# A change to a kernel

A Trainium2 kernel in raw Bass. Each change is traced through the code before it is run; then its result is given, and at the end why.

## The inputs

From the reference program:

~~~python
D_MODEL = 1024
BATCH = 1
SEQ = 256
DEPTH = 2
DEC_BATCH = 8
DEC_SEQ = 1
PAST_LEN = 2048
PAGE_SIZE = 128
RWKV_HEADS = 8
RWKV_HEAD_DIM = 64
RWKV_WIDTH = RWKV_HEADS * RWKV_HEAD_DIM
DECAY_LORA = 64
ICLR_LORA = 64
GATE_LORA = 128
GN_EPS = 64e-5
MLA_HEADS = 8
QK_NOPE_DIM = 64
QK_ROPE_DIM = 32
V_HEAD_DIM = 64
MLA_WIDTH = MLA_HEADS * V_HEAD_DIM
Q_LORA = 256
KV_LORA = 128
ROPE_THETA = 10000.0
MLA_SCALE = (QK_NOPE_DIM + QK_ROPE_DIM) ** -0.5
Q_BLOCK = 128
RWKV_PROJ = 3 * RWKV_WIDTH + DECAY_LORA + ICLR_LORA + GATE_LORA
MLA_PROJ = Q_LORA + KV_LORA + QK_ROPE_DIM
IN_PROJ = RWKV_PROJ + MLA_PROJ
MIX_WIDTH = RWKV_WIDTH + MLA_WIDTH
N_MEM = 256
MEM_HEADS = 4
MEM_HEAD_DIM = D_MODEL // MEM_HEADS
D_FF = 2816
RMS_EPS = 1e-6
kernel_name = 'hymba_rwkv7_mla_macaron_step'
~~~

The reference program's inputs, by name, type and shape:

~~~text
x_prompt: float32 [1, 256, 1024]
x_sample: float32 [8, 1, 1024]
cache_ckv: float32 [2, 160, 128, 128]
cache_krope: float32 [2, 160, 128, 32]
state_wkv: float32 [2, 8, 8, 64, 64]
state_shift: float32 [2, 8, 1792]
cache_mem_k: float32 [2, 8, 256, 4, 256]
cache_mem_v: float32 [2, 8, 256, 4, 256]
page_table: int32 [8, 16]
mem_prompt: float32 [1, 256, 1024]
norm_ffn1: float32 [2, 1024]
ffn1_w_gate: float32 [2, 1024, 2816]
ffn1_w_up: float32 [2, 1024, 2816]
ffn1_w_down: float32 [2, 2816, 1024]
norm_mix: float32 [2, 1024]
w_in: float32 [2, 1024, 2208]
shift_mu: float32 [2, 1792]
rwkv_w0: float32 [2, 512]
rwkv_w_up: float32 [2, 64, 512]
rwkv_a0: float32 [2, 512]
rwkv_a_up: float32 [2, 64, 512]
rwkv_g_up: float32 [2, 128, 512]
rwkv_k_k: float32 [2, 512]
rwkv_k_a: float32 [2, 512]
rwkv_r_k: float32 [2, 8, 64]
rwkv_gn_w: float32 [2, 512]
rwkv_gn_b: float32 [2, 512]
mla_q_norm: float32 [2, 256]
mla_w_uq: float32 [2, 256, 768]
mla_kv_norm: float32 [2, 128]
mla_w_uk: float32 [2, 128, 8, 64]
mla_w_uv: float32 [2, 128, 8, 64]
w_out: float32 [2, 1024, 1024]
norm_cross: float32 [2, 1024]
norm_mem: float32 [2, 1024]
mem_w_q: float32 [2, 1024, 1024]
mem_w_k: float32 [2, 1024, 1024]
mem_w_v: float32 [2, 1024, 1024]
mem_w_o: float32 [2, 1024, 1024]
norm_ffn2: float32 [2, 1024]
ffn2_w_gate: float32 [2, 1024, 2816]
ffn2_w_up: float32 [2, 1024, 2816]
ffn2_w_down: float32 [2, 2816, 1024]
norm_final: float32 [1024]
~~~

## The kernel

This version passes the check below. Parts that the changes do not touch are left out, as marked.

~~~python
from contextlib import ExitStack
import numpy as np
import concourse.bass as bass
from concourse import mybir
ALU = mybir.AluOpType
ACT = mybir.ActivationFunctionType
AX = mybir.AxisListType
F32 = mybir.dt.float32
I32 = mybir.dt.int32
P = 128
DEPTH, D, SEQ, NS = 2, 1024, 256, 8
NT = SEQ + NS
KD = D // P
FF = 2816
KF = FF // P
H, HD = 8, 64
NJ = H // 2
RW = 14
NOPE, ROPE, CL = 64, 32, 128
QT = 2
# ... lines 21 to 26 left out
MH, MD, NM = 4, 256, 256
MLA_SCALE = (NOPE + ROPE) ** -0.5
MEM_SCALE = MD ** -0.5
RMS_EPS, GN_EPS = 1e-6, 64e-5
DECAY_C = float(np.exp(-0.5))
NEG = -1e30
VEC = {}
for _name, _tiles in (("ffn1", 8), ("mix", 8), ("cross", 8), ("ffn2", 8), ("mem", 8), ("mu", 14), ("w0", 4),
# ... lines 35 to 37 left out
NV = sum(t for _, t in VEC.values())
# ... lines 39 to 44 left out
SW = {}
for _name, _cols in (("uq_nope", QT * NJ * P), ("uq_rope", QT * 2 * P), ("uk", NJ * CL), ("uv", H * HD),
# ... lines 47 to 53 stand in the diff
    def __init__(self, name, sem, total, where, unit):
        self.name, self.sem, self.unit, self.where = name, sem, unit, where
        self.base, self.per = total
        self.count = {"before": 0, "layer": 0, "after": 0}
    def by(self, instruction, times=1):
        instruction.then_inc(self.sem, self.unit)
        self.count[self.where["phase"]] += times
# ... lines 61 to 63 left out
    def at(self, k):
        phase = self.where["phase"]
        if phase == "before":
            return self.sem, self.unit * k
        if phase == "after":
            return self.sem, self.unit * (self.base + DEPTH * self.per + k)
        return self.sem, self.where["layer"] * (self.unit * self.per) + (k + self.base) * self.unit
# ... lines 71 to 73 left out
    def by(self, instruction):
        self.shared.by(instruction)
        self.place = self.shared.count["layer"]
    def at(self, k):
        return self.shared.at(self.place)
MILESTONES = {
    "tensor_milestones": "ckv_turned qs_ready snew_ready sv_turned so_turned gn_mean bonus_ready gn_var "
                         "gate_up",
    "vector_milestones": "cq_ready ckv_ready kr_ready qs_out kk_raw logw_ready sv_ready state_ready so_ready so_out "
                         "z_cleared rkr_ready centred bonus_out rwkv_mixed memg_ready ms_less_max "
# ... lines 84 to 86 left out
MILESTONE_OF = {name: shared for shared, names in MILESTONES.items() for name in names.split()}
class Chain:
    def __init__(self, engine, done):
        self.engine, self.done = engine, done
    def __call__(self, instruction, signal=None):
        signal = signal or self.done
# ... lines 93 to 95 left out
class Region:
    def __init__(self, tensor, start, end):
        self.tensor, self.at, self.end = tensor, start, end
    def take(self, *dims, parts=P):
        n = int(np.prod(dims))
# ... lines 101 to 108 left out
def build(nc, t, totals):
# ... lines 110 to 112 left out
    def signal(name):
        if name in MILESTONE_OF:
            if name not in milestones:
                milestones[name] = Milestone(signal(MILESTONE_OF[name]), totals.get(name, 1))
            return milestones[name]
        if name not in signals:
            unit = 16 if "loaded" in name or "spread" in name or name == "stored" else 1
            signals[name] = Signal(name, ctx.enter_context(nc.semaphore(name)), totals.get(name, (0, 0)), where, unit)
        return signals[name]
    def sbuf(name, shape, dtype=F32):
        return ctx.enter_context(nc.sbuf_tensor(name, shape, dtype))
    with ctx:
        ctx.enter_context(nc.allow_non_contiguous_dma("small strided pieces"))
        bank = [ctx.enter_context(nc.psum_tensor(f"bank{i}", [P, 512], F32)) for i in range(8)]
        con = sbuf("con", [P, NC_])
        vectors = sbuf("vectors", [P, DEPTH * NV + KD])
        vec = sbuf("vec", [P, NV])
        ones = sbuf("ones", [P, P])
        xT = sbuf("xT", [P, KD, NT])
        hT = sbuf("hT", [P, KD, NT])
        sq = sbuf("sq", [P, KD, NT])
        rstd = sbuf("rstd", [P, NT])
        ring_a = sbuf("ring_a", [P, 2, 2, KD, P])
        ring_b = sbuf("ring_b", [P, 2, KF, P])
# ... lines 137 to 142 stand in the diff
        arena = sbuf("arena", [P, ARENA])
        vec_dram = nc.dram_tensor("sample_vectors", (6, NS, H * HD), F32, kind="Internal").ap()
# ... lines 145 to 149 left out
        def v(name, k=0):
            at, _ = VEC[name]
            return vec[:, at + k:at + k + 1]
        def sw(name, **dims):
            at, n = SW[name]
# ... lines 155 to 160 stand in the diff
        r = Region(arena, 0, ARENA)
        p = r.take(RW, NT)
# ... lines 163 to 227 left out
        S = r.take(32, HD)
# ... lines 229 to 243 left out
        mixT = hT
        r = Region(arena, 0, ARENA)
        memg = r.take(KD, NM)
        KT = r.take(KD, NM)
        V = r.take(2, D)
# ... lines 249 to 252 left out
        mem_k = r.take(2, KD * NM)
        mem_v = r.take(2, 2 * D)
        m_rows = r.take(NS, NM)
# ... lines 256 to 258 left out
        def mm(out, lhsT, rhs, start=True, stop=True):
            return nc.tensor.matmul(out, lhsT, rhs, start=start, stop=stop)
# ... lines 261 to 263 left out
        def wait_apart(engine, *waits):
            for s, value in waits:
                engine.wait_ge(s, value)
            if engine.engine in kept:
                engine.reg_alu(kept[engine.engine], kept[engine.engine], 16 * 3, ALU.bitwise_and)
# ... lines 269 to 275 left out
        def _(sp):
# ... lines 277 to 279 left out
            loaded.by(sp.dma_start(vectors[:], t["vectors"]))
            loaded.by(sp.dma_start(xT[:], t["x"]))
            def ffn(f, layer):
# ... lines 283 to 288 left out
                with sp.Fori(0, KD // 2) as i:
                    for u in range(2):
                        sp.wait_ge(*signal(f"down_used{u}").at(f * (KD // 2) + i))
# ... lines 292 to 299 stand in the diff
                for n in range(C_BLOCKS):
                    sp.wait_ge(*(used(n - C_SLOTS) if n >= C_SLOTS else signal("cross_ready").at(0)))
                    signal(f"block_loaded{n % C_SLOTS}").by(
                        sp.dma_start(ring_c[:, n % C_SLOTS], t["blocks"][layer, n]))
            where["phase"] = "layer"
            with sp.Fori(0, DEPTH) as layer:
                where["layer"] = layer
                ffn(0, layer)
                blocks(layer)
                ffn(1, layer)
        @block.gpsimd
        def _(pool):
            chain = Chain(pool, signal("pool_step"))
            stored = signal("stored")
# ... lines 314 to 324 left out
            with pool.Fori(0, DEPTH) as layer:
                where["layer"] = layer
                wait_apart(pool, signal("mix_added").at(0),
                           signal("cross_added").at(0))
# ... lines 329 to 335 left out
                stored.by(pool.dma_start(t["o_ckv"][layer], ckv))
                stored.by(pool.dma_start(t["o_krope"][layer], kr[0:ROPE, :]))
                wait_apart(pool, signal("shifted").at(RW))
                stored.by(pool.dma_start(t["o_shift"][layer], shift_out))
# ... lines 340 to 343 left out
                for b in range(3, NS):
# ... lines 345 to 352 left out
                    for n in range(6):
                        src = vec_dram[n].rearrange("b (h k) -> (b h) k", h=H)
                        src = src.rearrange("p (o k) -> p o k", o=1).broadcast_to([NS * H, 2, HD])
                        signal("svb_loaded").by(pool.dma_start(svb[:, n, :], src))
                    signal("svb_loaded").by(
                        pool.dma_start(svv, vec_dram[5].rearrange("b (g v) -> (b g) v", v=32)))
                wait_apart(pool, stored.at(3))
                wait_apart(pool, signal("state_ready").at(1))
                stored.by(pool.dma_start(t["o_wkv_s"][layer], S.rearrange("p a b -> p (a b)")))
# ... lines 362 to 366 left out
                wait_apart(pool, stored.at(4))
# ... lines 368 to 376 left out
                                c("lvl", LEVELS)[:, n:n + 1, :].broadcast_to([P, 4, P]), ALU.mult)
                            signal("level_ready").by(ins)
# ... lines 379 to 385 stand in the diff
                        wait_apart(pool, signal("mem_k_used").at(b - 1))
                    signal(f"mem_k_loaded{b % 2}").by(
# ... lines 388 to 396 left out
                wait_apart(pool, signal("kt_out").at(KD))
                stored.by(pool.dma_start(t["o_mem_k"][layer], KT))
# ... lines 399 to 401 left out
                stored.by(pool.dma_start(t["o_mem_v"][layer], V))
                for b in range(2, NS):
                    load_values(b)
                wait_apart(pool, stored.at(7))
            use_register(pool)
            where["phase"] = "after"
            wait_apart(pool, signal("final_ready").at(1))
            stored.by(pool.dma_start(t["y"], hT[:]))
# ... lines 410 to 428 stand in the diff
                        for k in range(KD):
                            last = mm(bank[2 + u][:, 0:NT], ring_a[:, u, 1, k, :], hT[:, k, :], k == 0, k == KD - 1)
                        signal(f"gu_used{u}").by(last, KF // 2)
                wait_apart(pe, *(signal(f"hidden_ready{u}").at((f + 1) * (KF // 2)) for u in range(2)))
                with pe.Fori(0, KD // 2) as i:
                    for u in range(2):
                        at = f * (KD // 2) + i
                        pe.wait_ge(*signal(f"down_loaded{u}").at(at + 1))
                        pe.wait_ge(*signal(f"ffn_added{u}").at(at))
                        for k in range(KF):
                            last = mm(bank[4 + u][:, 0:NT], ring_b[:, u, k, :], hidden[:, k, :], k == 0, k == KF - 1)
                        signal(f"down_used{u}").by(last, KD // 2)
# ... lines 441 to 461 stand in the diff
                            last = mm(bank[4][:, 0:NT], ones[:], sq[:, k, :], k == 0, k == QT - 1)
                        signal("mla_sum_ready").by(last)
                        signal("mla_sum_ready").by(mm(bank[5][:, 0:NT], ones[:], sq[:, QT, :]))
# ... lines 465 to 743 left out
            def chunk(T, cc):
# ... lines 745 to 756 left out
                for j in range(NJ):
                    cols = slice(j * P, j * P + P)
                    mm(bank[1][:, cols], tok[o0:o0 + CHUNK, 1, cols], U[o0:o0 + CHUNK, cols], True, False)
                    last = mm(bank[1][:, cols], tok[o0:o0 + CHUNK, 2, cols], tok[o0:o0 + CHUNK, 3, cols], False, True)
                signal("z_ready").by(last)
            def outputs(T):
                for j in range(NJ):
# ... lines 764 to 768 left out
                    for i in range(2):
                        h, m = 2 * j + i, NJ * i + j
                        part = out[HD * i:HD * i + HD, :]
                        nc.tensor.matmul(part, U[:, h * HD:h * HD + HD], MR_b[:, m, P:2 * P], start=False,
                                         stop=False, skip_group_check=True)
                        last = nc.tensor.matmul(part, tok[:, 3, h * HD:h * HD + HD], MR_k[:, m, P:2 * P],
                                                start=False, stop=True, skip_group_check=True)
                signal("rwkv_ready").by(last)
            def mix_out():
                pe.wait_ge(*signal("rwkv_mixed").at(1))
                for n in range(KD):
                    if n >= 4:
# ... lines 781 to 799 stand in the diff
                    wv = w.rearrange("p (k n) -> p k n", k=KD)
                    if n >= 2:
                        pe.wait_ge(*signal("v_out").at(n - 1))
                    for k in range(KD):
                        last = mm(bank[4 + T][:, 0:256], memg[:, k, T * P:T * P + P], wv[:, k, :], k == 0, k == KD - 1)
                    signal("v_ready").by(last)
# ... lines 806 to 809 left out
                    for h in range(MH):
                        out = bank[6 + b // 2 % 2][32 * h:32 * h + 32, (b % 2) * NM:(b % 2) * NM + NM]
# ... lines 812 to 818 left out
                def scores(u):
# ... lines 820 to 822 left out
                    for i in range(2):
                        for dt in range(2):
                            k = 2 * (2 * hp + i) + dt
                            last = mm(bank[4 + u % 2][:, i * NM:i * NM + NM], q[:, k, qt * P:qt * P + P], KT[:, k, :],
# ... lines 827 to 875 left out
                for n in range(KD):
                    if n >= 4:
                        pe.wait_ge(*signal("cross_added").at(n - 3))
                    project(C_O, n, n % 4, o, "cross_ready")
            where["phase"] = "before"
            pe.wait_ge(*signal("inputs_loaded").at(3))
            pe.wait_ge(*signal("ones_ready").at(1))
            keep_register(pe)
            for name in 'gu_used0 gu_used1 down_used0 down_used1 cross_ready'.split():
                signal(name).grant(pe)
# ... lines 886 to 903 stand in the diff
            def run(out, in_, func=ACT.Copy, done=None, **more):
                chain(nc.scalar.activation(out, in_, func, **more), signal(done) if done else None)
            def root(ap):
# ... lines 907 to 915 stand in the diff
                        at = f * (KF // 2) + i
                        act.wait_ge(*signal(f"gate_ready{u}").at(at + 1))
# ... lines 918 to 920 left out
            def mixing():
                dest = [cq[:, 0, :], cq[:, 1, :], ckv, kr_raw]
                for n in range(18):
                    act.wait_ge(*signal("proj_ready").at(n + 1))
# ... lines 925 to 927 left out
                    if n == 3:
                        run(sq[:, 0:QT, :].rearrange("p a b -> p (a b)"), cq.rearrange("p a b -> p (a b)"),
                            ACT.Square, "mla_sq_ready")
                        run(sq[:, QT, :], ckv, ACT.Square, "mla_sq_ready")
                    if n == 5:
                        root(rstd[:])
                        root(rstd[:])
# ... lines 935 to 956 left out
                def prepare_rwkv(s):
# ... lines 958 to 960 left out
                    if s == 1:
                        act.wait_ge(*signal("kk_raw").at(1))
                        run(w2.rearrange("p a b -> p (a b)"), kk.rearrange("p a b -> p (a b)"), ACT.Square,
# ... lines 964 to 1015 left out
            def rwkv():
                act.wait_ge(*signal("sample_out").at(NS))
                act.wait_ge(*signal("stored").at(3))
                for T in range(2):
                    act.wait_ge(*signal("decays").at(T + 1))
                    ts = slice(T * P, T * P + P)
                    run(dex, dex, ACT.Exp)
                    run(din, cum[:, :, ts], ACT.Exp)
                    run(dinv, cum[:, :, ts], ACT.Exp, "decays_ready", scale=-1.0)
# ... lines 1025 to 1047 left out
                run(e2.rearrange("p a b -> p (a b)"), oT_flat, ACT.Square, "gn_squared")
                root(e2.rearrange("p a b -> p (a b)"))
                act.wait_ge(*signal("gate_up").at(1))
                for j in range(NJ):
# ... lines 1052 to 1067 stand in the diff
                    act.wait_ge(*signal("mem_k_used").at(2 * n + 2))
                    run(rows(n), bank[6 + n % 2][:, 0:512], done="ms_rows")
# ... lines 1070 to 1093 left out
                for n in range(4):
                    act.wait_ge(*signal("mo_turned").at(n + 1))
                    for b in range(2):
                        run(o[:, :, SEQ + 2 * n + b].rearrange("p (h t) -> p t h", t=2),
                            bank[2 + n][:, 256 * b:256 * b + 256].rearrange("p (t h x) -> p t h x", t=2, h=MH)[:, :, :, 0],
# ... lines 1099 to 1127 stand in the diff
            def out_of(done):
                return signal(done) if done else None
            def tt(out, a, b, op, done=None):
                chain(nc.vector.tensor_tensor(out, a, b, op), out_of(done))
            def ts(out, a, s1, op0, s2=None, op1=None, done=None):
                if op1 is None:
                    chain(nc.vector.tensor_scalar(out, a, s1, None, op0), out_of(done))
                else:
                    chain(nc.vector.tensor_scalar(out, a, s1, s2, op0, op1), out_of(done))
# ... lines 1137 to 1142 left out
            def total(out, a, done=None):
                chain(nc.vector.tensor_reduce(out, a, AX.X, ALU.add), out_of(done))
            def clear(out, done=None):
                chain(nc.vector.memset(out, 0.0), out_of(done))
            def over(ap, *shape):
                return ap.rearrange("p (o n) -> p o n", o=1).broadcast_to(list(shape))
            def last_dim(ap, *shape):
                return ap.rearrange("p (n o) -> p n o", o=1).broadcast_to(list(shape))
            def flat(ap):
                return ap.rearrange("p a b -> p (a b)")
            def root_of_inverse(ap):
                k = signal("inverse_ready").count[where["phase"]] + 1
                chain(nc.vector.reciprocal(ap, ap), signal("inverse_ready"))
                dve.wait_ge(*signal("root_ready").at(k))
# ... lines 1157 to 1170 stand in the diff
                        dve.wait_ge(*signal(f"silu_ready{u}").at(at + 1))
                        dve.wait_ge(*signal(f"gu_used{u}").at(at + 1))
# ... lines 1173 to 1178 stand in the diff
                        dve.wait_ge(*signal(f"down_used{u}").at(at + 1))
                        signal(f"ffn_added{u}").by(
# ... lines 1181 to 1186 stand in the diff
                for u in range(2):
                    clear(ptmp[:, u, 0:1])
                clear(kr_group.rearrange("p a b -> p (a b)"))
                clear(qr_group.rearrange("p a b c -> p (a b c)"))
                dve.wait_ge(*signal("mla_sum_ready").at(1))
                inverse_rms(rstd[:], bank[4][:, 0:NT], QT * P, RMS_EPS)
                for k in range(QT):
                    stt(cq[:, k, :], cq[:, k, :], v("q_norm", k), rstd[:], ALU.mult, ALU.mult,
                        "cq_ready" if k else None)
                dve.wait_ge(*signal("mla_sum_ready").at(2))
                inverse_rms(rstd[:], bank[5][:, 0:NT], CL, RMS_EPS)
                stt(ckv, ckv, v("kv_norm"), rstd[:], ALU.mult, ALU.mult, "ckv_ready")
# ... lines 1199 to 1201 left out
                tt(kr, kr, diff, ALU.add, "kr_ready")
# ... lines 1203 to 1205 left out
                for n, j in enumerate([12, 13] + list(range(12))):
                    dve.wait_ge(*signal("proj_out").at(5 + n))
                    src = ptmp[:, n % 2, :]
                    tt(diff[:, 0:SEQ], src[:, 0:SEQ], src[:, 1:SEQ + 1], ALU.subtract)
                    tt(diff[:, SEQ:NT], shift0[:, j, :], src[:, SEQ + 1:NT + 1], ALU.subtract)
                    stt(p[:, j, :], diff, v("mu", j), src[:, 1:NT + 1], ALU.mult, ALU.add)
                    copy(shift_out[:, j, :], src[:, SEQ:NT + 1], "shifted")
                dve.wait_ge(*signal("ckv_turned").at(1))
                copy(ckv_tok.rearrange("p a b -> p (a b)"), bank[6][:, 0:256])
                for g in range(2):
# ... lines 1216 to 1218 left out
                    tt(qr[:, g, :], qr[:, g, :], diff, ALU.add, "qr_ready")
# ... lines 1220 to 1342 left out
            def rwkv():
                dve.wait_ge(*signal("omla_out").at(NJ))
                dve.wait_ge(*signal("stored").at(3))
# ... lines 1346 to 1348 left out
                for T in range(2):
                    cols = slice(T * P, T * P + P)
# ... lines 1351 to 1367 left out
                    for g in range(2):
# ... lines 1369 to 1372 left out
                        tt(X[:, hs, :], X[:, hs, :], over(ident, *four), ALU.add)
                        tt(XT[:, hs, :], MR_b[:, hs, 0:P], over(c("lvl")[:, 0:P], *four), ALU.mult)
                        tt(XT[:, hs, :], XT[:, hs, :], over(ident, *four), ALU.add, "x_out")
# ... lines 1376 to 1383 left out
                    for cc in range(2):
# ... lines 1385 to 1388 left out
                        tt(U[o0:o0 + CHUNK, :], bank[0][o0:o0 + CHUNK, 0:512], Y0[o0:o0 + CHUNK, :], ALU.add, "u_out")
                        dve.wait_ge(*signal("z_ready").at(n + 1))
                        tt(Z[:, (n + 1) % 3, :], Z[:, n % 3, :], bank[1][:, 0:512], ALU.add)
# ... lines 1392 to 1394 left out
                for j in range(NJ):
                    ts(e1[:, j, :], e1[:, j, :], v("r_k", j), ALU.mult, done="rkr_ready" if j == NJ - 1 else None)
                dve.wait_ge(*signal("gn_mean").at(1))
                for j in range(NJ):
                    stt(oT[:, j, :], bank[j][:, 0:NT], -1.0 / HD, oT[:, j, :], ALU.mult, ALU.add,
# ... lines 1400 to 1405 left out
                for j in range(NJ):
                    ts(e2[:, j, :], bank[j][:, 0:NT], 1.0 / HD, ALU.mult, GN_EPS, ALU.add)
                root_of_inverse(flat(e2))
                tt(flat(oT), flat(oT), flat(e2), ALU.mult)
                for j in range(NJ):
                    ts(oT[:, j, :], oT[:, j, :], v("gn_w", j), ALU.mult, v("gn_b", j), ALU.add)
# ... lines 1412 to 1424 stand in the diff
                def less_max(u):
                    ps = bank[4 + u % 2][:, 0:512].rearrange("p (h k) -> p h k", h=2)
# ... lines 1427 to 1429 left out
                    tt(pr, ps, last_dim(m_st[:, 6, 0:2], P, 2, NM), ALU.subtract, "m_less_max")
                less_max(0)
                for u in range(4):
# ... lines 1433 to 1438 left out
                    tt(pr, pr, last_dim(m_st[:, 7, 0:2], P, 2, NM), ALU.mult, "m_prob_ready")
                dve.wait_ge(*signal("ms_rows").at(4))
                largest(m_st[:, 0, :], m_rows)
                tt(m_rows, m_rows, last_dim(m_st[:, 0, :], P, NS, NM), ALU.subtract, "ms_less_max")
                dve.wait_ge(*signal("ms_exp_ready").at(1))
# ... lines 1444 to 1452 stand in the diff
            ts(rows_idx[:], rows_idx[:], PER, ALU.mult)
# ... lines 1454 to 1460 stand in the diff
                where["layer"] = layer
                copy(vec[:], vectors[:, bass.ds(layer * NV, NV)])
                norm(1, lambda k: v("ffn1", k), xT, hT, "h_ready")
                ffn(0)
                norm(2, lambda k: v("mix", k), xT, hT, "h_ready")
                mixing()
                ts(rows_idx[:], rows_idx[:], t["cache_ckv"].shape[1] * PER, ALU.add, done="index_ready")
                rwkv()
                cross()
                norm(5, lambda k: v("ffn2", k), xT, hT, "h_ready")
                dve.wait_ge(*signal("stored").at(7))
# ... lines 1472 to 1478 stand in the diff
    con = np.zeros((P, NC_), np.float32)
    def put(name, a):
        at, n = CON[name]
        con[:, at:at + n] = a.reshape(P, n)
    i = np.arange(P)
    row, col = i[:, None], i[None, :]
    put("ident", np.eye(P))
    put("blk", (row // HD == col // HD).astype(np.float32))
    rot = np.where((row == col + 16) & (col % 32 < 16), -1.0, 0.0) + np.where((row == col - 16) & (col % 32 >= 16), 1.0, 0.0)
    put("rot", rot)
    put("sel", np.stack([(row == 32 * g + col % 32) for g in range(4)], 1).astype(np.float32))
    pos = np.concatenate([np.arange(SEQ), np.full(NS, PAST)]).astype(np.float32)
    inv = np.float32(10000.0) ** (-np.arange(16, dtype=np.float32) / np.float32(16))
    ang = pos[None, :] * inv[i % 16][:, None]
    put("cos", np.cos(ang))
    put("sin", np.sin(ang))
    put("causal", np.where(col <= row, 0.0, NEG))
    same = row // CHUNK == col // CHUNK
    strict, incl = same & (row < col), same & (row <= col)
    put("mk", np.stack([strict, incl], 1).astype(np.float32))
    put("mb", np.stack([strict * 1.0, incl * -1.0], 1))
# ... lines 1500 to 1502 left out
    put("lvl", np.stack(lvl, 1))
    put("neg0", level(col, row, 0) * -1.0)
    put("keep", np.broadcast_to(np.arange(SEQ) % CHUNK != 0, (P, SEQ)).astype(np.float32))
    return con
def kernel(**inputs):
    import concourse.bacc as bacc
    from concourse.bass_utils import run_bass_kernel_spmd
    a = {k: np.asarray(v) for k, v in inputs.items()}
    L = DEPTH
    def cols(w, n):
        _, k, m = w.shape
        return w.reshape(L, k // P, P, m // n, n).transpose(0, 3, 2, 1, 4)
    def rows(v):
        return v.reshape(L, -1, P).transpose(0, 2, 1)
    arrays = {"constants": lay_out_constants()}
    for f in ("ffn1", "ffn2"):
        arrays[f"{f}_gu"] = np.stack([cols(a[f"{f}_w_gate"], P), cols(a[f"{f}_w_up"], P)], 3)
        arrays[f"{f}_down"] = cols(a[f"{f}_w_down"], P)
    w_in = a["w_in"]
    q0 = RW * P
    w_in = np.concatenate([w_in[:, :, q0:q0 + QT * P + CL]] + [w_in[:, :, q0 + QT * P + CL:]] * 4
                          + [w_in[:, :, q0 - 2 * P:q0], w_in[:, :, :q0 - 2 * P]], 2)
# ... lines 1525 to 1532 stand in the diff
    arrays["small"] = np.concatenate(
        [x.reshape(L, P, -1) for x in (uq[..., :NOPE], uq[..., NOPE:], uk, a["mla_w_uv"],
                                       np.concatenate([a["rwkv_w_up"], a["rwkv_a_up"]], 1), a["rwkv_g_up"])], 2)
    vec = np.concatenate([rows(v) for v in (
        a["norm_ffn1"], a["norm_mix"], a["norm_cross"], a["norm_ffn2"], a["norm_mem"], a["shift_mu"], a["rwkv_w0"],
        a["rwkv_a0"], a["rwkv_k_k"], a["rwkv_k_a"], a["rwkv_r_k"].reshape(L, -1), a["rwkv_gn_w"], a["rwkv_gn_b"],
        a["mla_q_norm"], a["mla_kv_norm"])], 2)
    arrays["vectors"] = np.concatenate([vec[0], vec[1], a["norm_final"].reshape(KD, P).T], 1)
    x = np.concatenate([a["x_prompt"][0], a["x_sample"][:, 0]], 0)
    arrays["x"] = x.T.reshape(KD, P, NT).transpose(1, 0, 2)
    arrays["mem"] = a["mem_prompt"][0].T.reshape(KD, P, NM).transpose(1, 0, 2)
    arrays["shift0"] = a["state_shift"].reshape(L, NS, RW, P).transpose(0, 3, 2, 1)
    arrays["cache_ckv"] = a["cache_ckv"]
    arrays["cache_krope"] = a["cache_krope"]
    arrays["state_wkv"] = a["state_wkv"]
    arrays["mem_k"] = a["cache_mem_k"].reshape(L, NS, NM, KD, P).transpose(0, 1, 4, 3, 2)
    arrays["mem_v"] = a["cache_mem_v"].reshape(L, NS, 2, P, D).transpose(0, 1, 3, 2, 4)
    arrays["pages"] = np.repeat(a["page_table"].T, PER, axis=0)
    arrays["page_part"] = np.repeat((np.arange(P, dtype=np.int32) % PER)[:, None], NS, axis=1)
    arrays = {k: np.ascontiguousarray(v) for k, v in arrays.items()}
    outs = {"y": (P, KD, NT), "o_ckv": (L, P, NT), "o_krope": (L, ROPE, NT), "o_wkv": (L, P, NJ, P),
            "o_shift": (L, P, RW, NS + 1), "o_mem_k": (L, P, KD, NM), "o_mem_v": (L, P, 2, D),
            "o_wkv_s": (L, P, 32 * HD)}
    totals = {}
    for _ in range(2):
        nc = bacc.Bacc("TRN2", target_bir_lowering=False, num_devices=1)
        t = {k: nc.dram_tensor(f"in_{k}", v.shape, mybir.dt.from_np(v.dtype), kind="ExternalInput").ap()
             for k, v in arrays.items()}
        t.update({k: nc.dram_tensor(f"out_{k}", s, F32, kind="ExternalOutput").ap() for k, s in outs.items()})
        totals = build(nc, t, totals)
    r = run_bass_kernel_spmd(nc, [{f"in_{k}": x for k, x in arrays.items()}], core_ids=[0]).results[0]
    got = {k: r[f"out_{k}"] for k in outs}
    y = got["y"].transpose(2, 1, 0).reshape(NT, D)
    ckv, kr = got["o_ckv"].transpose(0, 2, 1), got["o_krope"].transpose(0, 2, 1)
    wkv = np.stack([got["o_wkv"][:, HD * (h % 2):HD * (h % 2) + HD, h // 2, HD * (h % 2):HD * (h % 2) + HD]
                    for h in range(H)], 1).transpose(0, 1, 3, 2)[:, None]
    shift = got["o_shift"].transpose(0, 3, 2, 1).reshape(L, NS + 1, RW * P)
    mem_k = got["o_mem_k"].transpose(0, 3, 2, 1).reshape(L, 1, NM, MH, MD)
    mem_v = got["o_mem_v"].transpose(0, 2, 1, 3).reshape(L, 1, NM, MH, MD)
    out = (y[None, :SEQ], y[SEQ:, None], ckv[:, None, :SEQ], kr[:, None, :SEQ], wkv, shift[:, None, 0],
           mem_k, mem_v, ckv[:, SEQ:, None], kr[:, SEQ:, None], got["o_wkv_s"].reshape(L, NS, H, HD, HD),
           shift[:, 1:])
    return tuple(np.ascontiguousarray(o) for o in out)
~~~

## The check

Each version is built for the chip and then run in the instruction-level simulator with its race detector on. The run must end, and the outputs must be finite and agree with the reference within bounds. A version can fail by a data race, a semaphore race, a deadlock, NaN or inf, wrong values, a read of memory that it has not written, or a refusal by the build. The simulator fills memory that was never written with NaN and refuses most reads of bytes that still belong to an earlier tile.

## Change 1, to the kernel above

~~~diff
--- before.py
+++ after.py
@@ -47,7 +47,7 @@
                      ("wa_up", H * HD), ("g_up", H * HD)):
     SW[_name] = (sum(t for _, t in SW.values()), _cols)
 NSW = sum(t for _, t in SW.values())
-C_IN, C_OUT, C_MEMK, C_Q, C_MEMV, C_O = 0, 9, 13, 17, 21, 25
+C_IN, C_OUT, C_Q, C_MEMK, C_MEMV, C_O = 0, 9, 13, 17, 21, 25
 C_BLOCKS = 29
 C_SLOTS = 2
 class Signal:
@@ -137,6 +137,7 @@
         ring_c = sbuf("ring_c", [P, C_SLOTS, 2 * D])
         shift0 = sbuf("shift0", [P, RW, NS])
         small = sbuf("small", [P, NSW])
+        spare = sbuf("spare", [P, 1])
         rows_idx = sbuf("rows_idx", [P, NS], I32)
         part_idx = sbuf("part_idx", [P, NS], I32)
         ARENA = 25140
@@ -155,6 +156,7 @@
             ap = small[:, at:at + n]
             return ap.rearrange(f"p ({' '.join(dims)}) -> p {' '.join(dims)}", **dims) if dims else ap
         ident = c("ident")
+        squares, mem_squares = sq[:, 2, :], sq[:, 3, :]
         r = Region(arena, 0, ARENA)
         hidden = r.take(KF, NT)
         silu = r.take(2, NT)
@@ -292,8 +294,8 @@
                         signal(f"down_loaded{u}").by(
                             sp.dma_start(ring_b[:, u], down[layer, 2 * i + u]), KD // 2)
             def used(n):
-                for first, name in ((C_O, "cross_ready"), (C_MEMV, "v_ready"), (C_Q, "mq_ready"),
-                                    (C_MEMK, "kt_ready"), (C_OUT, "mix_ready"), (C_IN, "proj_ready")):
+                for first, name in ((C_O, "cross_ready"), (C_MEMV, "v_ready"), (C_MEMK, "kt_ready"),
+                                    (C_Q, "mq_ready"), (C_OUT, "mix_ready"), (C_IN, "proj_ready")):
                     if n >= first:
                         return signal(name).at(2 * (n - first) + 2)
             def blocks(layer):
@@ -379,7 +381,7 @@
                 wait_apart(pool, signal("z_out").at(4))
                 stored.by(pool.dma_start(t["o_wkv"][layer], Z[:, 1, :].rearrange("p (j v) -> p j v", j=NJ)))
                 wait_apart(pool, stored.at(5))
-                wait_apart(pool, signal("mix_added").at(KD))
+                wait_apart(pool, signal("rwkv_mixed").at(1))
                 signal("mem_loaded").by(pool.dma_start(memg, t["mem"]))
                 def load_keys(b):
                     if b >= 2:
@@ -410,19 +412,18 @@
             wait_apart(pool, stored.at(1))
         @block.tensor
         def _(pe):
-            def sum_squares(n, into=6):
-                pe.wait_ge(*signal("sq_ready").at(n))
-                for k in range(KD):
-                    last = mm(bank[into][:, 0:NT], ones[:], sq[:, k, :], k == 0, k == KD - 1)
-                signal("sumsq_ready").by(last)
+            def sum_squares(into=6, memory=False):
+                signal("sumsq_ready").by(mm(bank[into][:, 0:NT], ones[:], mem_squares if memory else squares))
             def ffn(f):
-                wait_apart(pe, signal("h_ready").at(3 * f + 1))
+                wait_apart(pe, signal("h_ready").at(6 * f + 1))
                 with pe.Fori(0, KF // 2) as i:
                     for u in range(2):
                         at = f * (KF // 2) + i
                         pe.wait_ge(*signal(f"gu_loaded{u}").at(at + 1))
                         pe.wait_ge(*signal(f"silu_ready{u}").at(at))
                         for k in range(KD):
+                            if k == KD // 2:
+                                pe.wait_ge(*signal("h_ready").at(6 * f + 2))
                             last = mm(bank[u][:, 0:NT], ring_a[:, u, 0, k, :], hT[:, k, :], k == 0, k == KD - 1)
                         signal(f"gate_ready{u}").by(last, KF // 2)
                         pe.wait_ge(*signal(f"hidden_ready{u}").at(at))
@@ -441,21 +442,22 @@
             def block_of(n):
                 pe.wait_ge(*signal(f"block_loaded{n % C_SLOTS}").at(n // C_SLOTS + 1))
                 return ring_c[:, n % C_SLOTS, :]
-            def project(first, tile, n, rhs, ready, width=NT):
+            def project(first, tile, n, rhs, ready, width=NT, h=None):
                 blk = first + tile // 2
                 if tile % 2 == 0:
                     block_of(blk)
                 w = ring_c[:, blk % C_SLOTS, :].rearrange("p (u k n) -> p u k n", u=2, k=KD)
                 for k in range(KD):
+                    if h and tile == 0 and k % (KD // 2) == 0:
+                        pe.wait_ge(*signal("h_ready").at(h + 2 * k // KD))
                     last = mm(bank[n][:, 0:width], w[:, tile % 2, k, :], rhs[:, k, 0:width], k == 0, k == KD - 1)
                 signal(ready).by(last)
                 return last
             def mixing():
-                pe.wait_ge(*signal("h_ready").at(2))
                 for n in range(18):
                     if n >= 4:
                         pe.wait_ge(*signal("proj_out").at(n - 3))
-                    project(C_IN, n, n % 4, hT, "proj_ready")
+                    project(C_IN, n, n % 4, hT, "proj_ready", h=3)
                     if n == 5:
                         pe.wait_ge(*signal("mla_sq_ready").at(2))
                         for k in range(QT):
@@ -781,19 +783,21 @@
                         pe.wait_ge(*signal("mix_added").at(n - 3))
                     project(C_OUT, n, n % 4, mixT, "mix_ready")
             def cross():
-                sum_squares(3)
-                sum_squares(4, 5)
-                pe.wait_ge(*signal("memg_ready").at(1))
+                pe.wait_ge(*signal("squares_added").at(KD))
                 pe.wait_ge(*signal("mix_added").at(KD))
+                sum_squares(5)
                 for n in range(KD):
                     if n >= 4:
-                        pe.wait_ge(*signal("kt_out").at(n - 3))
+                        pe.wait_ge(*signal("mq_out").at(n - 3))
+                    if n == 6:
+                        pe.wait_ge(*signal("squares_added").at(2 * KD))
+                        sum_squares(memory=True)
+                    project(C_Q, n, n % 4, hT, "mq_ready", h=5)
+                pe.wait_ge(*signal("memg_ready").at(1))
+                for n in range(KD):
+                    pe.wait_ge(*signal("mq_out" if n < 4 else "kt_out").at(KD if n < 4 else n - 3))
                     project(C_MEMK, n, n % 4, memg, "kt_ready", NM)
-                pe.wait_ge(*signal("h_ready").at(3))
-                for n in range(KD):
-                    pe.wait_ge(*signal("kt_out" if n < 4 else "mq_out").at(KD if n < 4 else n - 3))
-                    project(C_Q, n, n % 4, hT, "mq_ready")
-                pe.wait_ge(*signal("mq_out").at(KD))
+                pe.wait_ge(*signal("kt_out").at(KD))
                 for n in range(8):
                     b, T = n, n % 2
                     w = (block_of(C_MEMV + n // 2) if T == 0 else w)
@@ -886,18 +890,25 @@
             where["phase"] = "layer"
             with pe.Fori(0, DEPTH) as layer:
                 where["layer"] = layer
-                sum_squares(1)
+                for u in range(2):
+                    pe.wait_ge(*signal(f"part_added{u}").at(0))
+                sum_squares()
                 ffn(0)
-                sum_squares(2)
+                for u in range(2):
+                    pe.wait_ge(*signal(f"part_added{u}").at(KD // 2))
+                sum_squares()
                 mixing()
                 rwkv()
                 mix_out()
                 cross()
-                sum_squares(5)
+                pe.wait_ge(*signal("squares_added").at(3 * KD))
+                sum_squares()
                 ffn(1)
             use_register(pe)
             where["phase"] = "after"
-            sum_squares(1)
+            for u in range(2):
+                pe.wait_ge(*signal(f"part_added{u}").at(0))
+            sum_squares()
         @block.scalar
         def _(act):
             chain = Chain(act, signal("act_step"))
@@ -907,9 +918,9 @@
                 k = signal("root_ready").count[where["phase"]] + 1
                 act.wait_ge(*signal("inverse_ready").at(k))
                 run(ap, ap, ACT.Sqrt, "root_ready")
-            def square(src):
-                run(sq[:].rearrange("p a b -> p (a b)"), src.rearrange("p a b -> p (a b)"), ACT.Square, "sq_ready")
-                root(rstd[:])
+            def root_of_norm(width=NT):
+                run(spare[:, 0:1], spare[:, 0:1], ACT.Sqrt)
+                root(rstd[:, 0:width])
             def ffn(f):
                 with act.Fori(0, KF // 2) as i:
                     for u in range(2):
@@ -1052,16 +1063,15 @@
                     run(gate[:, j, :], bank[4 + j][:, 0:NT], done="gate_out" if j == NJ - 1 else None)
             oT_flat = oT.rearrange("p a b -> p (a b)")
             def cross():
-                act.wait_ge(*signal("mem_loaded").at(1))
-                run(sq[:, :, 0:NM], memg, ACT.Square, "sq_ready")
-                root(rstd[:, 0:NM])
-                square(xT[:])
+                root_of_norm()
+                for n in range(KD):
+                    if n == 6:
+                        root(rstd[:, 0:NM])
+                    act.wait_ge(*signal("mq_ready").at(n + 1))
+                    run(q[:, n, :], bank[n % 4][:, 0:NT], done="mq_out")
                 for n in range(KD):
                     act.wait_ge(*signal("kt_ready").at(n + 1))
                     run(KT[:, n, :], bank[n % 4][:, 0:NM], done="kt_out")
-                for n in range(KD):
-                    act.wait_ge(*signal("mq_ready").at(n + 1))
-                    run(q[:, n, :], bank[n % 4][:, 0:NT], done="mq_out")
                 def rows(n):
                     return m_rows[:, 2 * n:2 * n + 2, :].rearrange("p b m -> p (b m)")
                 for n in range(4):
@@ -1099,29 +1109,23 @@
                             done="mo_out" if b else None)
             where["phase"] = "before"
             act.wait_ge(*signal("inputs_loaded").at(3))
+            act.wait_ge(*signal("ones_ready").at(1))
+            run(spare[:], ones[:, 0:1])
             for name in 'silu_ready0 silu_ready1'.split():
                 signal(name).grant(act)
             where["phase"] = "layer"
             with act.Fori(0, DEPTH) as layer:
                 where["layer"] = layer
-                for u in range(2):
-                    act.wait_ge(*signal(f"ffn_added{u}").at(0))
-                square(xT[:])
+                root_of_norm()
                 ffn(0)
-                for u in range(2):
-                    act.wait_ge(*signal(f"ffn_added{u}").at(KD // 2))
-                square(xT[:])
+                root_of_norm()
                 mixing()
                 rwkv()
-                act.wait_ge(*signal("mix_added").at(KD))
                 cross()
-                act.wait_ge(*signal("cross_added").at(KD))
-                square(xT[:])
+                root_of_norm()
                 ffn(1)
             where["phase"] = "after"
-            for u in range(2):
-                act.wait_ge(*signal(f"ffn_added{u}").at(0))
-            square(xT[:])
+            root_of_norm()
         @block.vector
         def _(dve):
             chain = Chain(dve, signal("dve_step"))
@@ -1157,14 +1161,19 @@
             def inverse_rms(out, sums, n, eps):
                 ts(out, sums, 1.0 / n, ALU.mult, eps, ALU.add)
                 root_of_inverse(out)
-            def norm(n, gain, src, dst, done, width=NT, into=6):
+            def norm(n, gain, src, dst, done, width=NT, into=6, halves=True):
                 dve.wait_ge(*signal("sumsq_ready").at(n))
-                inverse_rms(rstd[:, 0:width], bank[into][:, 0:width], D, RMS_EPS)
+                ts(rstd[:, 0:width], bank[into][:, 0:width], 1.0 / D, ALU.mult, RMS_EPS, ALU.add)
+                root_of_inverse(rstd[:, 0:width])
                 for k in range(KD):
                     stt(dst[:, k, 0:width], src[:, k, 0:width], gain(k), rstd[:, 0:width], ALU.mult, ALU.mult,
-                        done if k == KD - 1 else None)
+                        done if k == KD - 1 or k == KD // 2 - 1 and halves else None)
+            def add_square(src, into, part):
+                n = src.shape[-1]
+                tt(sq[:, part, 0:n], src, src, ALU.mult)
+                tt(into[:, 0:n], into[:, 0:n], sq[:, part, 0:n], ALU.add, "squares_added")
             def ffn(f):
-                wait_apart(dve, signal("h_ready").at(3 * f + 1))
+                wait_apart(dve, signal("h_ready").at(6 * f + 2))
                 with dve.Fori(0, KF // 2) as i:
                     for u in range(2):
                         at = f * (KF // 2) + i
@@ -1173,6 +1182,8 @@
                         signal(f"hidden_ready{u}").by(
                             nc.vector.tensor_tensor(hidden[:, 2 * i + u, :], silu[:, u, :], bank[2 + u][:, 0:NT],
                                                     ALU.mult), KF // 2)
+                clear(squares)
+                wait_apart(dve, signal("h_ready").at(6 * f + 2))
                 with dve.Fori(0, KD // 2) as i:
                     for u in range(2):
                         at = f * (KD // 2) + i
@@ -1181,6 +1192,14 @@
                             nc.vector.scalar_tensor_tensor(out=xT[:, 2 * i + u, :], in0=bank[4 + u][:, 0:NT],
                                                            scalar=0.5, in1=xT[:, 2 * i + u, :], op0=ALU.mult,
                                                            op1=ALU.add), KD // 2)
+                        dve.wait_ge(*signal(f"ffn_added{u}").at(at + 1))
+                        signal(f"part_ready{u}").by(
+                            nc.vector.tensor_tensor(sq[:, u, :], xT[:, 2 * i + u, :], xT[:, 2 * i + u, :],
+                                                    ALU.mult), KD // 2)
+                        dve.wait_ge(*signal(f"part_ready{u}").at(at + 1))
+                        signal(f"part_added{u}").by(
+                            nc.vector.tensor_tensor(squares, squares, sq[:, u, :], ALU.add), KD // 2)
+                        dve.wait_ge(*signal(f"part_added{u}").at(at + 1))
                 for u in range(2):
                     dve.wait_ge(*signal(f"ffn_added{u}").at((f + 1) * (KD // 2)))
             def mixing():
@@ -1412,13 +1431,20 @@
                 tt(flat(oT), flat(oT), flat(bonus), ALU.add)
                 dve.wait_ge(*signal("gate_out").at(1))
                 tt(flat(oT), flat(oT), flat(gate), ALU.mult, "rwkv_mixed")
+                clear(squares)
                 for n in range(KD):
                     dve.wait_ge(*signal("mix_ready").at(n + 1))
                     tt(xT[:, n, :], xT[:, n, :], bank[n % 4][:, 0:NT], ALU.add, "mix_added")
+                    add_square(xT[:, n, :], squares, n % 2)
             def cross():
                 dve.wait_ge(*signal("stored").at(5))
-                norm(3, lambda k: v("mem", k), memg, memg, "memg_ready", NM)
-                norm(4, lambda k: v("cross", k), xT, hT, "h_ready", into=5)
+                norm(3, lambda k: v("cross", k), xT, hT, "h_ready", into=5)
+                clear(mem_squares)
+                dve.wait_ge(*signal("mem_loaded").at(1))
+                for k in range(KD):
+                    add_square(memg[:, k, :], mem_squares, k % 2)
+                dve.wait_ge(*signal("stored").at(5))
+                norm(4, lambda k: v("mem", k), memg, memg, "memg_ready", NM, halves=False)
                 for n in range(8):
                     dve.wait_ge(*signal("v_ready").at(n + 1))
                     copy(V[:, n % 2, (n // 2) * 256:(n // 2) * 256 + 256], bank[4 + n % 2][:, 0:256], "v_out")
@@ -1444,9 +1470,11 @@
                 total(m_st[:, 1, :], m_rows)
                 chain(nc.vector.reciprocal(m_st[:, 1, :], m_st[:, 1, :]))
                 tt(m_rows, m_rows, last_dim(m_st[:, 1, :], P, NS, NM), ALU.mult, "ms_prob_ready")
+                clear(squares)
                 for n in range(KD):
                     dve.wait_ge(*signal("cross_ready").at(n + 1))
                     tt(xT[:, n, :], xT[:, n, :], bank[n % 4][:, 0:NT], ALU.add, "cross_added")
+                    add_square(xT[:, n, :], squares, n % 2)
             where["phase"] = "before"
             chain(nc.vector.memset(ones[:], 1.0), signal("ones_ready"))
             dve.wait_ge(*signal("index_loaded").at(2))
@@ -1454,7 +1482,10 @@
             tt(rows_idx[:], rows_idx[:], part_idx[:], ALU.add, "index_ready")
             dve.wait_ge(*signal("inputs_loaded").at(3))
             keep_register(dve)
-            for name in 'hidden_ready0 hidden_ready1 ffn_added0 ffn_added1 mix_added cross_added'.split():
+            clear(squares)
+            for k in range(KD):
+                add_square(xT[:, k, :], squares, k % 2)
+            for name in 'part_added0 part_added1 hidden_ready0 hidden_ready1 ffn_added0 ffn_added1 mix_added cross_added'.split():
                 signal(name).grant(dve)
             where["phase"] = "layer"
             with dve.Fori(0, DEPTH) as layer:
@@ -1472,7 +1503,8 @@
                 ffn(1)
             use_register(dve)
             where["phase"] = "after"
-            norm(1, lambda k: vectors[:, DEPTH * NV + k:DEPTH * NV + k + 1], xT, hT, "final_ready")
+            norm(1, lambda k: vectors[:, DEPTH * NV + k:DEPTH * NV + k + 1], xT, hT, "final_ready",
+                 halves=False)
     return ({name: (s.count["before"], s.count["layer"]) for name, s in signals.items()}
             | {name: m.place for name, m in milestones.items()})
 def lay_out_constants():
@@ -1525,8 +1557,8 @@
     def pairs(w):
         t = cols(w, P)
         return t.reshape(L, t.shape[1] // 2, 2, P, KD, P).transpose(0, 1, 3, 2, 4, 5).reshape(L, -1, P, 2 * D)
-    arrays["blocks"] = np.concatenate([pairs(w_in), pairs(a["w_out"]), pairs(a["mem_w_k"]),
-                                       pairs(a["mem_w_q"]), cols(a["mem_w_v"], 2 * P).reshape(L, -1, P, 2 * D),
+    arrays["blocks"] = np.concatenate([pairs(w_in), pairs(a["w_out"]), pairs(a["mem_w_q"]),
+                                       pairs(a["mem_w_k"]), cols(a["mem_w_v"], 2 * P).reshape(L, -1, P, 2 * D),
                                        pairs(a["mem_w_o"])], 1)
     uq = a["mla_w_uq"].reshape(L, QT, P, H, NOPE + ROPE).transpose(0, 2, 1, 3, 4)
     uk = a["mla_w_uk"].transpose(0, 2, 3, 1).reshape(L, NJ, P, CL).transpose(0, 2, 1, 3)
~~~

### Trace

1. Inventory, in diff order.
- Constants: C_Q becomes 13 and C_MEMK 17. `spare` [P, 1] is new. `squares` is `sq[:, 2, :]`, `mem_squares` is `sq[:, 3, :]`.
- Sync: `used` tests C_MEMK before C_Q.
- Pool: the load of `memg` waits for `rwkv_mixed`, not `mix_added` at KD.
- PE: `sum_squares` is one matmul into bank 6 or 5; `h_ready` counts two per norm; `project` gains `h`; cross runs Q before MEMK; part_added and squares_added replace sq_ready.
- ACT: squares and their waits go; `root_of_norm` and the `spare` write arrive; q is evacuated before KT.
- DVE: `norm` signals halves; `add_square`; ffn gains part_ready and part_added; the norm order in cross changes; a first sum and a grant are made "before".
- Host: mem_w_q and mem_w_k swap in `blocks`.

2. Blocks. Do ring positions, weights and release signals agree? Blocks 13 to 16 are now Q on the host, in `project(C_Q, ...)` and in `used` (17 > n >= 13 gives mq_ready). Block 17 is K, with kt_ready. Block 15 waits for used(13) = mq_ready at 2, the second tile of block 13. Block 19 waits for kt_ready at 2. PE consumes 13..16, then 17..20, then 21 onward, in the load order. These agree.

3. h_ready numbering. Each halved norm adds 2: ffn1 1,2; mix 3,4; cross 5,6; ffn2 7,8. The memory norm signals memg_ready only. `6 * f + 1` is 1 and 7, `+ 2` is 2 and 8. In `project`, `h + 2 * k // KD` at k=0 is h and at k=4 is h+1, so 3,4 and 5,6. Tile 0 alone waits, and later tiles follow it on PE. Is hT[:, 0:4] complete at the first half? `norm` issues k=0..3 through Chain, whose last lines are left out; the in-place sequences (`reciprocal` after `ts` on rstd) only work if Chain waits on each completion. The signal is attached to k=3.

4. sumsq_ready and roots. PE order in a layer: ffn1 1, mix 2, cross 3 (bank 5), memory 4 (bank 6), ffn2 5. DVE asks for 1, 2, 3 with `into=5`, 4 with bank 6, then 5. ACT roots run in the same order: root_of_norm, root_of_norm, the mixing and rwkv roots, then cross root_of_norm followed by the NM root. "after" uses 1 on both sides.

5. part_added. `by(..., KD // 2)` twice per layer gives 8 per u; the grant gives base 1. Layer 0 at(0) waits for 1, which comes after the "before" add_squares in DVE's program. After ffn(0), at(4) is 5 = grant + 4. Layer 1 at(0) is 9. "after" is 1 + 16 = 17. Inside DVE, ffn(1) trip i=0 has at=4: waits ffn_added 6, part_ready 5 (no grant), part_added 6; each follows its increment. The body of `grant` is left out; the old ffn_added grants had the same role.

6. squares_added. "before" adds 8 as base; per layer 8 in mix, 8 in memory, 8 in cross, 24. PE waits KD, 2*KD and 3*KD in that order, against single-engine increments, so no other increment can satisfy a wait.

7. Do the sq slots collide? In mixing ACT writes `sq[:, 0:QT, :]` and `sq[:, QT, :]`, and QT = 2, so the last is `squares`. PE's mix sum read that slot, but ACT writes at n=3 after proj_ready 4, raised by later matmuls; the tensor engine page of the Trainium skill says matmuls complete in program order. DVE's use of slots 0 and 1 ended before h_ready 3. PE reads the slot again for `mla_sum_ready`, which DVE awaits at 2 long before `clear(squares)` following rwkv_mixed. In ffn the clear follows the norm's wait on sumsq_ready. In cross it follows sumsq 3 and 4.

8. Same-engine hazards on DVE, where the vector page warns that DRAIN does not make a read after write safe. In ffn: xT written with ffn_added, awaited; sq[:, u] written with part_ready, awaited; squares updated with part_added, awaited before the other u touches squares. `add_square` goes through Chain. This closes.

9. NaN check. `clear(mem_squares)` clears all 264 columns, adds fill 256, and the matmul reads 264: all written. `spare` is written from `ones` after ones_ready, before the first Sqrt. `squares` is cleared before the first layer and xT follows inputs_loaded at 3.

10. Could the early `memg` load hit live arena bytes? memg takes arena floats 0 to 2047, where `p` also lies. After rwkv_mixed, DVE works on xT, banks 0..3 and sq; PE's mix_out reads mixT, which is hT, and ring_c; ACT has finished, since `gate_out` precedes rwkv_mixed. Pool has waited for stored at 5, covering the five stores before it. The key loads come after that point too, and the same holds for them so far as printed; lines 388 to 396 are left out.

11. ACT lost its `mix_added` wait. Its first arena write in cross is q, after mq_ready 1, which follows h_ready 5, which follows DVE's `stored` at 5 at the top of cross. KT follows kt_ready, later still. Losing `cross_added` before ffn(1) leaves root(rstd) waiting on inverse_ready after squares_added 3*KD, which is stronger.

12. Silu lies at 5808 to 6335 and V at 4096 to 6143, so silu in ffn(1) touches bytes that o_mem_v reads, while DVE waits for `stored` at 7 only after its norm. Is that order lost by the change? ACT's removed wait was cross_added, never stored. Lines 1070 to 1093 of ACT's cross are left out and may hold one; the printed lines cannot settle it, and the change removes nothing that ordered it.

13. Deadlock around n == 6. PE at n=6 needs mq_out 3 and squares_added 16. DVE reaches the memory sums after norm 3 and mem_loaded; Pool needs only rwkv_mixed and stores. ACT drains q0..q5, then waits for the mem inverse, which needs sumsq 4, issued by PE before tile 6. No cycle. PE's tile 7 needs mq_out 4. MEMK n=0..3 needs mq_out 8, all produced by ACT before KT; n=4 needs kt_out 1.

14. PSUM. Sum into bank 5 follows rwkv_mixed, so gate reads of banks 4..7 are over; DVE reads bank 5 while PE waits on h_ready 5. Bank 6 is read by DVE before memg_ready, and the later rows in banks 6 and 7 come after that wait. Tile 0 of Q into bank 0 follows mix_added 8. K into banks 0..3 follows mq_out 8. V into banks 4 and 5 comes later on PE, after h_ready 6, so bank 5 was read by then.

15. Operands and space. tensor_tensor, memset and Sqrt on fp32 SBUF are legal; the matmul moves 264 columns, within a bank. `spare` is a few bytes; the full total cannot be formed. Register use by the extra waits inside Fori is not settled by printed lines.

16. Weighing. Counts, slots, banks and order all close. The riskiest new access is Pool's early DMA into memg, closed by `signal("rwkv_mixed").at(1)` with stored at 5; left-out lines are the remaining doubt. The forecast is a pass.

Verdict before the run: it passes the check (chance of passing: 80 in 100).

### Result

The version passed the check.

## Why change 1 passed

A near version failed with a data race:

~~~text
RaceCondition: Single-core race (core 0)
READ(hT) without proper synchronization with prior op WRITE(hT) which is DVE instruction #1307, but this READ is only synchronized with DVE instructions through #1306. The current op is SDMA packets on SWDGE queue 0 (qPoolDynamic) engines 0,1,2,3,4,5,6,7,8,9,10,11,12,13,14,15 (#108 on engine 0).
[cut]
~~~

From that version to this one:

~~~diff
--- before.py
+++ after.py
@@ -1444,4 +1444,5 @@
                 for k in range(KD):
                     add_square(memg[:, k, :], mem_squares, k % 2)
+                dve.wait_ge(*signal("stored").at(5))
                 norm(4, lambda k: v("mem", k), memg, memg, "memg_ready", NM, halves=False)
                 for n in range(8):
@@ -1503,5 +1504,6 @@
             use_register(dve)
             where["phase"] = "after"
-            norm(1, lambda k: vectors[:, DEPTH * NV + k:DEPTH * NV + k + 1], xT, hT, "final_ready")
+            norm(1, lambda k: vectors[:, DEPTH * NV + k:DEPTH * NV + k + 1], xT, hT, "final_ready",
+                 halves=False)
     return ({name: (s.count["before"], s.count["layer"]) for name, s in signals.items()}
             | {name: m.place for name, m in milestones.items()})
~~~

The easiest place to break is the final store. The new `norm` signals `done if k == KD - 1 or k == KD // 2 - 1 and halves else None`, so with the default `halves=True` a norm raises `done` twice, after k=3 and after k=7. Pool's consumer is unchanged: `wait_apart(pool, signal("final_ready").at(1))`, then `pool.dma_start(t["y"], hT[:])`, which reads all eight tiles. With two increments, a count of 1 says only that tiles 0 to 3 are written. `halves=False` in the "after" call leaves one increment, at k=7, so a wait for 1 covers the whole of hT.

The near version lacked that argument. Its message names a Pool queue DMA reading hT, ordered with DVE through #1306 and not with the write #1307. Likely #1306 is the k=3 write and #1307 the k=4 write, since the message does not print k. In the kernel before the change `norm` signalled only at k=7, and that protected the same wait.

The deciding rule comes from the code's own counts and the message: a wait for 1 is met by the first of two increments.

The near diff also adds a second `dve.wait_ge(*signal("stored").at(5))` in cross, where the first line already waits for that value. The message concerns hT, and no run isolates that line.

The trace in hindsight. The forecast was right, but no step tested the deciding pair. Step 3 came nearest: it counted the `h_ready` increments and noted that the memory norm signals only `memg_ready`. It never set `final_ready` at 1 against the number of increments in the last norm. Step 4's remark on "after" concerns `sumsq_ready`. Step 16 named the memg load as riskiest, while the neighbouring failure was the final store of hT.



Steps 3, 5, 10, 12 and 15 leaned on left-out lines: Chain's tail, `grant`, the key loads, ACT's middle part of cross, and the registers and space total. The pass settles the build, and that the race detector found no conflict over V and silu in that run; it settles nothing about the chip.

To carry over. When a shared helper begins to signal its semaphore more than once per call, recount every consumer of every semaphore passed to it, including calls after the loop whose wait for 1 guards a read of the whole buffer.
